# Placement of the v-normalisation finishing step among the gated C-mixer work items of the first half

A Trainium2 kernel in Tile, reviewed for correctness before it was run.

## The reference

~~~python
import jax, jax.numpy as jnp
from jax import lax
import numpy as np
D_MODEL = 1024
BATCH = 1
SEQ = 512
DEPTH = 2
DEC_BATCH = 8
DEC_SEQ = 1
PAST_LEN = 4096
PAGE_SIZE = 128
EXPAND = 2
D_A = D_MODEL
D_B = D_MODEL
D_AB = D_A + D_B
CONV_A_WIDTH = 31
CONV_B_WIDTH = 3
D_C = EXPAND * D_MODEL
N_C_HEADS = 8
C_HEAD_DIM = D_C // N_C_HEADS
CHUNK = 128
N_EVEN = (DEPTH + 1) // 2
N_ODD = DEPTH // 2
AB_SPLITS = (D_A, 2 * D_A, 2 * D_A + D_B, 2 * D_A + 2 * D_B, 2 * D_A + 3 * D_B)
AB_IN = 2 * D_A + 3 * D_B + D_AB
C_IN = 3 * D_C
DEEPNORM_ALPHA = (2 * DEPTH) ** 0.25
DEEPNORM_BETA = (8 * DEPTH) ** -0.25
LN_EPS = 1e-5
kernel_name = "hybrid_conformer_shortconv_chunkgmlp_decode_step"
def layer_norm(x, g, b):
    xf = x.astype(jnp.float32)
    mu = jnp.mean(xf, axis=-1, keepdims=True)
    var = jnp.mean(jnp.square(xf - mu), axis=-1, keepdims=True)
    y = (xf - mu) * lax.rsqrt(var + LN_EPS) * g.astype(jnp.float32) + b.astype(jnp.float32)
    return y.astype(x.dtype)
def causal_dwconv(x, buf, w, bias):
    width = w.shape[0]
    xp = jnp.concatenate([buf.astype(x.dtype), x], axis=1)
    y = lax.conv_general_dilated(
        xp, w[:, None, :].astype(x.dtype), window_strides=(1,), padding='VALID',
        dimension_numbers=('NWC', 'WIO', 'NWC'), feature_group_count=x.shape[-1])
    if bias is not None:
        y = y + bias.astype(x.dtype)
    return y, xp[:, xp.shape[1] - (width - 1):]
def ab_mixer(x, buf_a, buf_b, w_in, conv_a_w, conv_a_b, norm_a_g, norm_a_b, conv_b_w, w_out):
    z = jnp.einsum('bld,de->ble', x, w_in)
    a_val, a_gate, b_post, c_pre, h, g = jnp.split(z, AB_SPLITS, axis=-1)
    a = a_val * jax.nn.sigmoid(a_gate)
    a, new_a = causal_dwconv(a, buf_a, conv_a_w, conv_a_b)
    a = jax.nn.silu(layer_norm(a, norm_a_g, norm_a_b))
    s, new_b = causal_dwconv(c_pre * h, buf_b, conv_b_w, None)
    bo = b_post * s
    y = jnp.concatenate([a, bo], axis=-1) * jax.nn.silu(g)
    return jnp.einsum('ble,ed->bld', y, w_out), new_a, new_b
def c_mixer(x, w_in, w_s, b_s, norm_v_g, norm_v_b, w_out):
    z = jnp.einsum('bld,de->ble', x, w_in)
    u, v, g = jnp.split(z, (D_C, 2 * D_C), axis=-1)
    u = jax.nn.gelu(u)
    v = layer_norm(jax.nn.gelu(v), norm_v_g, norm_v_b)
    bsz, seq = v.shape[0], v.shape[1]
    n_chunks = -(-seq // CHUNK)
    pad = n_chunks * CHUNK - seq
    vc = jnp.pad(v, ((0, 0), (0, pad), (0, 0))).reshape(bsz, n_chunks, CHUNK, N_C_HEADS, C_HEAD_DIM)
    w_causal = w_s * jnp.tril(jnp.ones((CHUNK, CHUNK), w_s.dtype))
    mix = jnp.einsum('hts,bnshd->bnthd', w_causal, vc) + jnp.transpose(b_s)[None, None, :, :, None]
    mix = mix.reshape(bsz, n_chunks * CHUNK, D_C)[:, :seq]
    y = u * mix * jax.nn.silu(g)
    return jnp.einsum('ble,ed->bld', y, w_out), v
def setup_inputs(seed: int = 0) -> dict:
    key = jax.random.key(seed)
    ks = jax.random.split(key, 20)
    f32 = jnp.float32
    nrm = lambda k, shape, s: jax.random.normal(k, shape, f32) * s
    return {
        "x_prompt": nrm(ks[0], (BATCH, SEQ, D_MODEL), 1.0),
        "x_sample": nrm(ks[1], (DEC_BATCH, DEC_SEQ, D_MODEL), 1.0),
        "cache_conv_a": nrm(ks[2], (N_EVEN, DEC_BATCH, CONV_A_WIDTH - 1, D_A), 0.5),
        "cache_conv_b": nrm(ks[3], (N_EVEN, DEC_BATCH, CONV_B_WIDTH - 1, D_B), 1.0),
        "w_in_ab": nrm(ks[4], (N_EVEN, D_MODEL, AB_IN), D_MODEL ** -0.5),
        "conv_a_w": nrm(ks[5], (N_EVEN, CONV_A_WIDTH, D_A), CONV_A_WIDTH ** -0.5),
        "conv_a_b": nrm(ks[6], (N_EVEN, D_A), 0.02),
        "norm_a_g": 1.0 + nrm(ks[7], (N_EVEN, D_A), 0.05),
        "norm_a_b": nrm(ks[8], (N_EVEN, D_A), 0.02),
        "conv_b_w": nrm(ks[9], (N_EVEN, CONV_B_WIDTH, D_B), CONV_B_WIDTH ** -0.5),
        "w_out_ab": nrm(ks[10], (N_EVEN, D_AB, D_MODEL), DEEPNORM_BETA * D_AB ** -0.5),
        "w_in_c": nrm(ks[11], (N_ODD, D_MODEL, C_IN), D_MODEL ** -0.5),
        "w_s_c": nrm(ks[12], (N_ODD, N_C_HEADS, CHUNK, CHUNK), CHUNK ** -0.5),
        "b_s_c": 1.0 + nrm(ks[13], (N_ODD, N_C_HEADS, CHUNK), 0.1),
        "norm_v_g": 1.0 + nrm(ks[14], (N_ODD, D_C), 0.05),
        "norm_v_b": nrm(ks[15], (N_ODD, D_C), 0.02),
        "w_out_c": nrm(ks[16], (N_ODD, D_C, D_MODEL), DEEPNORM_BETA * D_C ** -0.5),
        "ln_g": 1.0 + nrm(ks[17], (DEPTH, D_MODEL), 0.05),
        "ln_b": nrm(ks[18], (DEPTH, D_MODEL), 0.02),
    }
def reference(x_prompt, x_sample, cache_conv_a, cache_conv_b, w_in_ab, conv_a_w, conv_a_b,
              norm_a_g, norm_a_b, conv_b_w, w_out_ab, w_in_c, w_s_c, b_s_c, norm_v_g, norm_v_b,
              w_out_c, ln_g, ln_b):
    xp, xs = x_prompt, x_sample
    bp = x_prompt.shape[0]
    conv_a_p, conv_a_s, conv_b_p, conv_b_s, v_c_s = [], [], [], [], []
    for l in range(DEPTH):
        if l % 2 == 0:
            e = l // 2
            params = (w_in_ab[e], conv_a_w[e], conv_a_b[e], norm_a_g[e], norm_a_b[e], conv_b_w[e], w_out_ab[e])
            zero_a = jnp.zeros((bp, CONV_A_WIDTH - 1, D_A), xp.dtype)
            zero_b = jnp.zeros((bp, CONV_B_WIDTH - 1, D_B), xp.dtype)
            out_p, na_p, nb_p = ab_mixer(xp, zero_a, zero_b, *params)
            out_s, na_s, nb_s = ab_mixer(xs, cache_conv_a[e], cache_conv_b[e], *params)
            conv_a_p.append(na_p); conv_b_p.append(nb_p)
            conv_a_s.append(na_s); conv_b_s.append(nb_s)
        else:
            o = l // 2
            params = (w_in_c[o], w_s_c[o], b_s_c[o], norm_v_g[o], norm_v_b[o], w_out_c[o])
            out_p, _ = c_mixer(xp, *params)
            out_s, v_s = c_mixer(xs, *params)
            v_c_s.append(v_s)
        xp = layer_norm(DEEPNORM_ALPHA * xp + out_p, ln_g[l], ln_b[l])
        xs = layer_norm(DEEPNORM_ALPHA * xs + out_s, ln_g[l], ln_b[l])
    return (xp, xs, jnp.stack(conv_a_p), jnp.stack(conv_a_s), jnp.stack(conv_b_p),
            jnp.stack(conv_b_s), jnp.stack(v_c_s))
_drawn_inputs = setup_inputs
def setup_inputs(seed=0):
    import zlib
    import numpy as np
    out = dict(_drawn_inputs(seed))
    spreads = {}
    factors = {'conv_a_b': 8.0, 'norm_a_g': 8.0, 'norm_a_b': 31.193, 'b_s_c': 3.692, 'norm_v_b': 2.752}
    for name, (base, spread) in spreads.items():
        noise = np.random.default_rng([zlib.crc32(name.encode()), seed]).standard_normal(out[name].shape)
        drawn = base * np.exp(spread * noise) if base else spread * noise
        out[name] = __import__('jax').numpy.asarray(drawn.astype(out[name].dtype))
    for name, factor in factors.items():
        out[name] = (out[name] * factor).astype(out[name].dtype)
    return out
~~~

## The kernel before

This version passed the check below.

~~~python
import math
from contextlib import ExitStack
import concourse.bass as bass
import concourse.tile as tile
from concourse import mybir
from concourse._compat import with_exitstack
from concourse.masks import make_identity
F32 = mybir.dt.float32
F32R = mybir.dt.float32r
BF16 = mybir.dt.bfloat16
AF = mybir.ActivationFunctionType
ALU = mybir.AluOpType
AX = mybir.AxisListType
P = 128
D = 1024
E2 = 2048
SEQ = 512
NS = 8
T = SEQ + NS
TH = T // 2
KT = 8
WA = 31
WB = 3
PADA = WA - 1
PADB = WB - 1
NH = 8
NC = 4
ALPHA = 4.0 ** 0.25
EPS = 1e-5
PA_W = 0
PA_B = 31
PA_G = 32
PA_BB = 33
PB_W = 34
LN0_G, LN0_B, LN1_G, LN1_B = 37, 38, 39, 40
NPA = 41
WSLOTS = 12
NRAW = 4
AHEAD = 10
VPAIRS = (10, 13)
FORMS_AT = (4, 5, 6, 7)
V_FINISH = 1
def _plan(text):
    return [(t[0], *map(int, t[1:])) for t in text.split()]
PLAN = (
    _plan("u01 u2 g01 g2 u34 u5 g34 g5 u67 g6 g7"),
    _plan("u01 u2 g01 g2 u34 u5 g34 g5 u67 g6 g7"),
)
CUT = 260
NWARM = 28
DVE_BIAS = (5, 7)
@with_exitstack
def decoder_kernel(
    ctx: ExitStack,
    tc: tile.TileContext,
    xT: bass.AP,
    w0: bass.AP,
    wu: bass.AP,
    cache_a: bass.AP,
    cache_b: bass.AP,
    pa_in: bass.AP,
    pv_in: bass.AP,
    wsT_in: bass.AP,
    bs_in: bass.AP,
    ws00_in: bass.AP,
    y_out: bass.AP,
    cap_out: bass.AP,
    cas_out: bass.AP,
    cbp_out: bass.AP,
    cbs_out: bass.AP,
    vs_out: bass.AP,
):
    nc = tc.nc
    const = ctx.enter_context(tc.tile_pool(name="const", bufs=1))
    slots = ctx.enter_context(tc.tile_pool(name="slots", bufs=1))
    wpool = ctx.enter_context(tc.tile_pool(name="wpool", bufs=1))
    tpool = ctx.enter_context(tc.tile_pool(name="tpool", bufs=1))
    tiny = ctx.enter_context(tc.tile_pool(name="tiny", bufs=1))
    cps = ctx.enter_context(tc.tile_pool(name="cps", bufs=2, space=bass.MemoryType.PSUM))
    zps = ctx.enter_context(tc.tile_pool(name="zps", bufs=2, space=bass.MemoryType.PSUM))
    mps = ctx.enter_context(tc.tile_pool(name="mps", bufs=2, space=bass.MemoryType.PSUM))
    spill = ctx.enter_context(tc.tile_pool(name="spill", bufs=1, space=bass.MemoryType.DRAM))
    def xs_slot(dt, name):
        return slots.tile([P, T], dt, tag="X", name=name, bufs=16)
    def y_slot(dt, name, n=T):
        return slots.tile([P, n], dt, tag="Y", name=name, bufs=17)
    def r_slot(name, dt=F32, shape=(P, T)):
        return slots.tile(list(shape), dt, tag="R", name=name, bufs=16)
    def tmp(name):
        return tpool.tile([P, T], F32, tag="T", name=name, bufs=7)
    def btmp(name):
        return tpool.tile([P, T], F32, tag="B", name=name, bufs=4)
    def zt(name):
        return zps.tile([P, 2, 512], F32, tag="z", name=name)
    def mt(name):
        return mps.tile([P, 512], F32, tag="m", name=name)
    def zh(z):
        return z[:, :, :TH]
    def two(t):
        return t.rearrange("p (a b) -> p a b", a=2)
    def hs(h):
        return slice(h * TH, (h + 1) * TH)
    def w_slot(name, shape=(P, KT, P), tag="W"):
        return wpool.tile(list(shape), F32R, tag=tag, name=name, bufs={"W": WSLOTS, "M": 3, "raw": NRAW}[tag])
    def load_raw(n):
        raw = wpool.tile([P, KT, P], F32, tag="raw", name=f"raw_{n}", bufs=NRAW)
        nc.sync.dma_start(raw, wu[n - 2])
        return raw
    class Chain:
        def __init__(self):
            self.last = None
        def add(self, make):
            if self.last is None:
                self.last = make().ins
            else:
                with tc.issue_after(self.last):
                    ins = make().ins
                self.last = ins
    casts = Chain()
    def high(out, src, n):
        if n >= 72 + min(VPAIRS, default=16):
            casts.add(lambda: nc.scalar.copy(out, src))
        else:
            nc.scalar.copy(out, src)
    def parts(n, raw, tags=("W", "W"), kind="w"):
        hi = w_slot(f"{kind}hi_{n}", tag=tags[0])
        high(hi, raw, n)
        lo = w_slot(f"{kind}lo_{n}", tag=tags[1])
        if n in BY_DMA and kind == "w":
            nc.scalar.mul(lo, raw, -1.0)
            nc.gpsimd.dma_start(lo, wu[n - 2], accum_op=ALU.add)
        else:
            nc.vector.tensor_tensor(lo, raw, hi.bitcast(F32), op=ALU.subtract)
        return hi, lo
    def load_unit(n):
        return parts(n, load_raw(n), EXTRA.get(n, ("W", "W")))
    def load_pair(n1, n2):
        r1, r2 = load_raw(n1), load_raw(n2)
        w = {}
        def part(key, src, n):
            t = w_slot(f"w{key}_{n1}", (P, 2, 4, P))
            high(t[:, 0], src, n)
            nc.vector.tensor_tensor(t[:, 1], src, t[:, 0].bitcast(F32), op=ALU.subtract)
            w[key] = lambda k: (t[:, 0, k], t[:, 1, k])
        part("a11", r1[:, :4], n1)
        nc.vector.tensor_tensor(r2[:, :4], r2[:, :4], r2[:, 4:], op=ALU.add)
        part("s1", r2[:, :4], n2)
        part("a12", r1[:, 4:], n1)
        nc.vector.tensor_tensor(r1[:, :4], r1[:, :4], r2[:, :4], op=ALU.add)
        part("s2", r1[:, :4], n1)
        part("a22", r2[:, 4:], n2)
        nc.vector.tensor_tensor(r2[:, 4:], r1[:, :4], r2[:, 4:], op=ALU.subtract)
        part("s3", r2[:, 4:], n2)
        nc.vector.tensor_tensor(r1[:, 4:], r1[:, 4:], r1[:, :4], op=ALU.add)
        part("s4", r1[:, 4:], n1)
        return w
    BY_DMA = set(range(10, 50)) | set(range(72, 78))
    EXTRA = {}
    for base in (64, 128):
        EXTRA[base + 6] = ("M", "M")
        EXTRA[base + 7] = ("M", "raw")
    JOBS = [(n,) for n in range(2, 72)]
    v = 0
    while v < 16:
        JOBS += [(72 + v, 73 + v)] if v in VPAIRS else [(72 + v,)]
        v += 2 if v in VPAIRS else 1
    def c_unit(half, tag, i):
        return 88 + 24 * half + 8 * (i // 4) + (0 if tag == "u" else 4) + i % 4
    for half in range(2):
        JOBS += [tuple(c_unit(half, tag, i) for i in ii) for tag, *ii in PLAN[half]]
        JOBS += [(88 + 24 * half + n,) for n in range(16, 24)]
    place = {job: j for j, job in enumerate(JOBS)}
    loaded = []
    def need(*job):
        j = place[job]
        ahead = lambda: sum(2 if len(q) == 1 else 7 for q in JOBS[j + 1 : len(loaded)])
        while len(loaded) < len(JOBS) and (len(loaded) <= j or ahead() < AHEAD):
            q = JOBS[len(loaded)]
            loaded.append(load_unit(*q) if len(q) == 1 else load_pair(*q))
        return loaded[j]
    def unit(n):
        return need(n)
    def mm(ps, w, ah, al, c):
        hi, lo = w
        for k in range(KT):
            for j, (a, b) in enumerate(((hi, ah), (lo, ah), (hi, al))):
                nc.tensor.matmul(
                    ps,
                    a[:, k, :],
                    b[k][:, c],
                    start=(k == 0 and j == 0),
                    stop=(k == KT - 1 and j == 2),
                )
    def halves(z):
        return [z[:, h, :] for h in range(2)]
    def mm2(z, w, ah, al, ks=range(KT)):
        hi, lo = w
        for k in ks:
            for h in range(2):
                for j, (a, b) in enumerate(((hi, ah), (lo, ah), (hi, al))):
                    nc.tensor.matmul(
                        z[h][:, :TH],
                        a[:, k, :],
                        b[k][:, hs(h)],
                        start=(k == 0 and j == 0),
                        stop=(k == KT - 1 and j == 2),
                    )
    warm = const.tile([P, P], BF16, name="warm")
    nc.vector.memset(warm, 1.0)
    wps = mt("warm")
    for j in range(NWARM):
        nc.tensor.matmul(wps[:, :P], warm, warm, start=True, stop=True)
    xh, xl = [], []
    w0h, w0l = [], []
    zg = zt("z_first")
    z0 = [[zg[:, j, :] for j in range(2)]]
    z0.append([cps.tile([P, SEQ], F32, tag="cv", name=f"z_first{j}") for j in range(2)])
    for k in range(KT):
        x = tmp(f"x_{k}")
        if k % 4 == 0:
            raw = wpool.tile([P, 4, 2, P], F32, tag="raw", name=f"raw_s{k}", bufs=NRAW)
            w0h.append(wpool.tile([P, 4, 2, P], F32R, tag="W", name=f"whi_s{k}", bufs=WSLOTS))
            w0l.append(wpool.tile([P, 4, 2, P], F32R, tag="W", name=f"wlo_s{k}", bufs=WSLOTS))
        q, j = k // 4, k % 4
        nc.sync.dma_start(raw[:, j], w0[:, k])
        cuts = 2 if k == 0 else 1
        for cut in range(cuts):
            c = slice(cut * T // cuts, (cut + 1) * T // cuts)
            nc.sync.dma_start(x[:, c], xT[:, k, c])
        h = xs_slot(F32R, f"xh_{k}")
        lo = xs_slot(F32R, f"xl_{k}")
        if k == 0:
            nc.vector.tensor_copy(w0h[q][:, j], raw[:, j])
        else:
            nc.scalar.copy(w0h[q][:, j], raw[:, j])
        nc.vector.tensor_tensor(w0l[q][:, j], raw[:, j], w0h[q][:, j].bitcast(F32), op=ALU.subtract)
        for cut in range(cuts):
            c = slice(cut * T // cuts, (cut + 1) * T // cuts)
            nc.scalar.copy(h[:, c], x[:, c])
            nc.vector.tensor_tensor(lo[:, c], x[:, c], h[:, c].bitcast(F32), op=ALU.subtract)
        xh.append(h)
        xl.append(lo)
        for m, (a, b) in enumerate(((w0h, xh), (w0l, xh), (w0h, xl))):
            for e in range(2):
                for hf in range(2):
                    nc.tensor.matmul(
                        z0[e][hf][:, :TH],
                        a[q][:, j, e, :],
                        b[k][:, hs(hf)],
                        start=(k == 0 and m == 0),
                        stop=(k == KT - 1 and m == 2),
                    )
    loaded.append(load_unit(2))
    pa = const.tile([P, KT, NPA], F32, name="pa")
    nc.sync.dma_start(pa, pa_in)
    ones_r = const.tile([P, P], F32R, name="ones_r")
    ones_d = ones_r.bitcast(F32)
    nc.gpsimd.memset(ones_d, 1.0 / D)
    ones_h = const.tile([P, P], F32, name="ones_h")
    nc.gpsimd.memset(ones_h, 2.0 / D)
    ident = const.tile([P, P], F32, name="ident")
    make_identity(nc, ident)
    eps = const.tile([P, 1], F32, name="eps")
    nc.gpsimd.memset(eps, EPS)
    neg_half = const.tile([P, NS], F32, name="neg_half")
    nc.gpsimd.memset(neg_half, -0.5)
    loaded.extend(load_unit(m) for m in range(3, 7))
    xs = []
    for j in range(2):
        t = wpool.tile([P, 4, NS, WA], F32, tag="M", name=f"xs_{j}", bufs=3)
        nc.sync.dma_start(t, cache_a[:, 4 * j : 4 * j + 4])
        xs.append(t)
    xb = tiny.tile([P, KT, NS, WB], F32, name="xb")
    nc.sync.dma_start(xb, cache_b)
    pv = const.tile([P, 2 * KT, 2], F32, name="pv")
    nc.sync.dma_start(pv, pv_in)
    ws00 = const.tile([P, NH], F32, name="ws00")
    nc.sync.dma_start(ws00, ws00_in)
    cA, sB = [], []
    apads, chs = [], []
    BG = 100000
    def one(j, name):
        if j % 2:
            return zt(name)[:, 0, :]
        return cps.tile([P, SEQ], F32, tag="cv", name=name)
    def soon():
        return tc.high_priority(3000)
    def background():
        return tc.high_priority(-BG)
    def conv_pair(pair):
        with background():
            acc = {}
            for i in pair:
                acc[i] = cps.tile([P, SEQ], F32, tag="cv", name=f"acc_{i}")
                nc.scalar.mul(acc[i], apads[i][:, 0:SEQ], pa[:, i, PA_W : PA_W + 1])
            for j in range(1, WA):
                for i in pair:
                    nc.vector.scalar_tensor_tensor(
                        acc[i],
                        apads[i][:, j : j + SEQ],
                        pa[:, i, PA_W + j : PA_W + j + 1],
                        acc[i],
                        op0=ALU.mult,
                        op1=ALU.add,
                    )
            for i in pair:
                nc.scalar.activation(
                    cA[i][:, :SEQ], acc[i], AF.Identity, bias=pa[:, i, PA_B : PA_B + 1]
                )
    n = 0
    for i in range(KT):
        if i == 0:
            z = zg
        else:
            z = zt(f"z_gate{i}")
            mm2(halves(z), unit(n), xh, xl)
        n += 1
        sg = tmp(f"sg_{i}")
        nc.scalar.activation(two(sg), zh(z), AF.Sigmoid)
        if i > 0:
            z = zt(f"z_val{i}")
            mm2(halves(z), unit(n), xh, xl)
        n += 1
        ap = y_slot(F32, f"apad_{i}", PADA + T)
        apads.append(ap)
        nc.gpsimd.memset(ap[:, :PADA], 0.0)
        if i == 0:
            for h in range(2):
                nc.vector.tensor_tensor(
                    ap[:, PADA + h * TH : PADA + (h + 1) * TH], z0[1][h][:, :TH], sg[:, hs(h)], op=ALU.mult
                )
        else:
            nc.vector.tensor_tensor(two(ap[:, PADA:]), zh(z), two(sg), op=ALU.mult)
        nc.gpsimd.tensor_copy(xs[i // 4][:, i % 4, :, PADA], ap[:, PADA + SEQ :])
        nc.gpsimd.dma_start(cap_out[:, i, :], ap[:, SEQ : SEQ + PADA])
        cA.append(r_slot(f"cA_{i}"))
        if i % 2 == 1:
            conv_pair((i - 1, i))
        z = zt(f"z_c{i}")
        mm2(halves(z), unit(n), xh, xl)
        n += 1
        c = tmp(f"c_{i}")
        nc.scalar.copy(two(c), zh(z))
        z = zt(f"z_h{i}")
        mm2(halves(z), unit(n), xh, xl)
        n += 1
        ch = y_slot(F32, f"ch_{i}", PADB + T)
        chs.append(ch)
        nc.gpsimd.memset(ch[:, :PADB], 0.0)
        nc.vector.tensor_tensor(two(ch[:, PADB:]), zh(z), two(c), op=ALU.mult)
        nc.gpsimd.tensor_copy(xb[:, i, :, PADB], ch[:, PADB + SEQ :])
        nc.gpsimd.dma_start(cbp_out[:, i, :], ch[:, SEQ : SEQ + PADB])
        s = r_slot(f"sB_{i}")
        sB.append(s)
        nc.scalar.mul(s[:, :SEQ], ch[:, 0:SEQ], pa[:, i, PB_W : PB_W + 1])
        for j in range(1, WB):
            nc.vector.scalar_tensor_tensor(
                s[:, :SEQ],
                ch[:, j : j + SEQ],
                pa[:, i, PB_W + j : PB_W + j + 1],
                s[:, :SEQ],
                op0=ALU.mult,
                op1=ALU.add,
            )
    nc.gpsimd.dma_start(cbs_out, xb)
    prodb = btmp("prodb")[:, : KT * NS * WB].rearrange("p (a b c) -> p a b c", a=KT, b=NS)
    nc.vector.tensor_tensor(
        prodb,
        xb,
        pa[:, :, None, PB_W : PB_W + WB].to_broadcast([P, KT, NS, WB]),
        op=ALU.mult,
    )
    sbs = tiny.tile([P, KT, NS], F32, name="sbs")
    nc.vector.tensor_reduce(sbs, prodb, axis=AX.X, op=ALU.add)
    for i in range(KT):
        nc.scalar.copy(sB[i][:, SEQ:], sbs[:, i, :])
    with background():
        for j in range(2):
            nc.gpsimd.dma_start(cas_out[:, 4 * j : 4 * j + 4], xs[j])
            proda = wpool.tile([P, 4, NS, WA], F32, tag="M", name=f"proda_{j}", bufs=3)
            nc.vector.tensor_tensor(
                proda,
                xs[j],
                pa[:, 4 * j : 4 * j + 4, None, PA_W : PA_W + WA].to_broadcast([P, 4, NS, WA]),
                op=ALU.mult,
            )
            cas = tiny.tile([P, 4, NS], F32, name=f"cas_{j}")
            nc.vector.tensor_reduce(cas, proda, axis=AX.X, op=ALU.add)
            for i in range(4 * j, 4 * j + 4):
                nc.scalar.activation(
                    cA[i][:, SEQ:], cas[:, i - 4 * j, :], AF.Identity, bias=pa[:, i, PA_B : PA_B + 1]
                )
    def mean_of(m, src, name):
        both = tpool.tile([P, T], F32R, tag="B", name=f"parts_{name}", bufs=4)
        nn = src.shape[-1]
        hi, lo = both[:, :nn], both[:, TH : TH + nn]
        nc.scalar.copy(hi, src)
        nc.vector.tensor_tensor(lo, src, hi.bitcast(F32), op=ALU.subtract)
        nc.tensor.matmul(m, ones_r, hi, start=True, stop=False)
        nc.tensor.matmul(m, ones_r, lo, start=False, stop=True)
    def col_stats(dst, src, func, bias=0.0):
        for h in range(2):
            m = mt("st")
            mean_of(m[:, :TH], src[:, hs(h)], f"col_{h}")
            nc.scalar.activation(dst[:, hs(h)], m[:, :TH], func, bias=bias)
    for i in range(KT):
        z = zt(f"z_post{i}")
        mm2(halves(z), unit(n), xh, xl)
        n += 1
        nc.vector.tensor_tensor(two(sB[i]), zh(z), two(sB[i]), op=ALU.mult)
    def split_y(i, g, other, tag, parts):
        h = y_slot(F32R, f"yh_{tag}{i}")
        lo = y_slot(F32R, f"yl_{tag}{i}")
        for j in range(parts):
            c = slice(j * T // parts, (j + 1) * T // parts)
            nc.vector.tensor_tensor(g[:, c], g[:, c], other[:, c], op=ALU.mult)
            nc.scalar.copy(h[:, c], g[:, c])
            nc.vector.tensor_tensor(lo[:, c], g[:, c], h[:, c].bitcast(F32), op=ALU.subtract)
        yh.append(h)
        yl.append(lo)
    def gated(br, tag):
        nonlocal n
        for i in range(KT):
            z = zt(f"z_g{tag}{i}")
            mm2(halves(z), unit(n), xh, xl)
            n += 1
            g = tmp(f"silu_{tag}{i}")
            if i == KT - 1:
                for h in range(2):
                    nc.scalar.activation(g[:, hs(h)], z[:, h, :TH], AF.Silu)
            else:
                nc.scalar.activation(two(g), zh(z), AF.Silu)
            split_y(i, g, br[i], tag, 2 if i == KT - 1 else 1)
    def norm_a():
        ssq = None
        tot = btmp("tot_a")
        nc.vector.tensor_tensor(tot, cA[0], cA[1], op=ALU.add)
        for i in range(2, KT):
            nc.vector.tensor_tensor(tot, tot, cA[i], op=ALU.add)
        mean = btmp("mean_a")
        col_stats(mean, tot, AF.Copy)
        for i in range(KT):
            nc.vector.tensor_tensor(cA[i], cA[i], mean, op=ALU.subtract)
            sq = btmp(f"sq_a{i}")
            nc.scalar.activation(sq, cA[i], AF.Square)
            if ssq is None:
                ssq = sq
            else:
                nc.vector.tensor_tensor(ssq, ssq, sq, op=ALU.add)
        rstd = btmp("rstd_a")
        col_stats(rstd, ssq, AF.Sqrt, bias=eps)
        nc.vector.reciprocal(rstd, rstd)
        for i in range(KT):
            nc.vector.tensor_tensor(cA[i], cA[i], rstd, op=ALU.mult)
            nc.scalar.activation(
                cA[i],
                cA[i],
                AF.Silu,
                scale=pa[:, i, PA_G : PA_G + 1],
                bias=pa[:, i, PA_BB : PA_BB + 1],
            )
    yh, yl = [], []
    gated(sB, "b")
    norm_a()
    res = []
    for d in range(KT):
        xr = tmp(f"xr_{d}")
        nc.sync.dma_start(xr, xT[:, d, :])
        r = r_slot(f"r_{d}")
        if d == 2:
            z = [cps.tile([P, SEQ], F32, tag="cv", name=f"z_o{d}{h}") for h in range(2)]
            mm2(z, unit(n), yh, yl)
            for h in range(2):
                nc.vector.scalar_tensor_tensor(
                    r[:, hs(h)], xr[:, hs(h)], ALPHA, z[h][:, :TH], op0=ALU.mult, op1=ALU.add
                )
        else:
            z = zt(f"z_o{d}")
            mm2(halves(z), unit(n), yh, yl)
            nc.vector.scalar_tensor_tensor(two(r), two(xr), ALPHA, zh(z), op0=ALU.mult, op1=ALU.add)
        n += 1
        res.append(r)
    yh, yl = [], []
    gated(cA, "a")
    def out_part(base, c0, c1, yh, yl, res, lnc, done, last=False, pool_sub=()):
        c = slice(c0, c1)
        nn = c1 - c0
        key = f"{base}_{c0}"
        tot = ssq = tot2 = None
        fold = KT - 1 if last else KT
        for d in range(KT):
            zb = one(d, f"z_p{key}_{d}")[:, :nn]
            mm(zb, unit(base + d), yh, yl, c)
            r = res[d][:, c]
            with soon():
                nc.vector.tensor_tensor(r, zb, r, op=ALU.add)
            if d == 1:
                tot = btmp(f"tot_{key}")[:, :nn]
                nc.vector.tensor_tensor(tot, res[0][:, c], r, op=ALU.add)
            elif d in (2, 3):
                nc.vector.tensor_tensor(tot, tot, r, op=ALU.add)
            if d < 3:
                continue
            if d == 3:
                sh = mt(f"shift_{key}")
                nc.tensor.matmul(sh[:, :nn], ones_h, tot, start=True, stop=True)
                for e in (4, 5, 0, 1, 2, 3, 6, 7):
                    nc.vector.tensor_tensor(res[e][:, c], res[e][:, c], sh[:, :nn], op=ALU.subtract)
            for e in range(4) if d == 3 else (d,):
                sq = tmp(f"sq_{key}_{e}")[:, :nn]
                nc.scalar.activation(sq, res[e][:, c], AF.Square)
                if e == 0:
                    ssq = sq
                elif e < fold:
                    nc.vector.tensor_tensor(ssq, ssq, sq, op=ALU.add)
            if d == 5:
                tot2 = btmp(f"tot2_{key}")[:, :nn]
                nc.vector.tensor_tensor(tot2, res[4][:, c], r, op=ALU.add)
            elif 5 < d < fold:
                nc.vector.tensor_tensor(tot2, tot2, r, op=ALU.add)
        def norm():
            m = mt(f"mean_{key}")
            q = mt(f"sqs_{key}")
            if last:
                nc.tensor.matmul(m[:, :nn], ones_d, tot2, start=True, stop=False)
                nc.tensor.matmul(m[:, :nn], ones_d, res[7][:, c], start=False, stop=True)
                nc.tensor.matmul(q[:, :nn], ones_d, ssq, start=True, stop=False)
                nc.tensor.matmul(q[:, :nn], ones_d, sq, start=False, stop=True)
            else:
                mean_of(m[:, :nn], tot2, f"tot_{key}")
                mean_of(q[:, :nn], ssq, f"ssq_{key}")
            msq = btmp(f"msq_{key}")[:, :nn]
            nc.scalar.activation(msq, m[:, :nn], AF.Square)
            if pool_sub:
                ms = btmp(f"ms_{key}")[:, :nn]
                nc.scalar.copy(ms, m[:, :nn])
            rstd = btmp(f"rstd_{key}")[:, :nn]
            with soon():
                nc.vector.tensor_tensor(rstd, q[:, :nn], msq, op=ALU.subtract)
                nc.scalar.activation(rstd, rstd, AF.Sqrt, bias=eps)
                nc.vector.reciprocal(rstd, rstd)
            for d in range(KT):
                r = res[d][:, c]
                if d in pool_sub:
                    nc.gpsimd.tensor_tensor(r, r, ms, op=ALU.subtract)
                else:
                    nc.vector.tensor_tensor(r, r, m[:, :nn], op=ALU.subtract)
            for d in range(KT):
                r = res[d][:, c]
                g = pa[:, d, lnc : lnc + 1]
                bias = pa[:, d, lnc + 1 : lnc + 2]
                if last:
                    if d % 4 == 0:
                        out = wpool.tile([P, 4, nn], F32, tag="raw", name=f"out_{d}", bufs=NRAW)
                    o = out[:, d % 4, :]
                    nc.vector.tensor_tensor(r, r, rstd, op=ALU.mult)
                    if d in DVE_BIAS:
                        nc.vector.tensor_scalar(o, r, g, bias, op0=ALU.mult, op1=ALU.add)
                    else:
                        nc.scalar.activation(o, r, AF.Identity, scale=g, bias=bias)
                    if d % 2 == 1:
                        e = d % 4
                        nc.sync.dma_start(y_out[:, d - 1 : d + 1, c], out[:, e - 1 : e + 1, :])
                    continue
                nc.vector.tensor_tensor(r, r, rstd, op=ALU.mult)
                nc.scalar.activation(r, r, AF.Identity, scale=g, bias=bias)
                done(d, c0, c1)
        return norm
    x1h = [None] * KT
    x1l = [None] * KT
    last_act = [None]
    def split_x1(d, c0, c1):
        c = slice(c0, c1)
        if c0 == 0:
            x1h[d] = xs_slot(F32R, f"x1h_{d}")
            x1l[d] = xs_slot(F32R, f"x1l_{d}")
        last_act[0] = nc.scalar.copy(x1h[d][:, c], res[d][:, c]).ins
        nc.vector.tensor_tensor(
            x1l[d][:, c], res[d][:, c], x1h[d][:, c].bitcast(F32), op=ALU.subtract
        )
    out_part(n, 0, TH, yh, yl, res, LN0_G, split_x1)()
    out_part(n, TH, T, yh, yl, res, LN0_G, split_x1)()
    n += KT
    NV = 2 * KT
    NVF = 6
    vt = [None] * NV
    vtok = [None] * NV
    vs = tiny.tile([P, NV, NS], F32, name="vs")
    stats = y_slot(F32, "stats", NC * NV * 6).rearrange("p (a b c) -> p a b c", a=NC, b=NV)
    def v_tok(i):
        nc.gpsimd.tensor_copy(vs[:, i, :], vt[i][:, SEQ:])
        m = mt(f"vt_{i}")
        for c in range(NC):
            nc.tensor.transpose(m[:, c * P : (c + 1) * P], vt[i][:, c * P : (c + 1) * P], ident)
        t = tmp(f"vtok_{i}")[:, :SEQ]
        nc.scalar.copy(t, m)
        for c in range(NC):
            nc.vector.bn_stats(stats[:, c, i, :], t[:, c * P : (c + 1) * P])
        vtok[i] = spill.tile([P, SEQ], F32, name=f"vd_{i}")
        nc.gpsimd.dma_start(vtok[i], t)
    xf = [[None] * 4 for _ in range(4)]
    def x_forms(k):
        b11, b12 = res[k][:, hs(0)], res[k][:, hs(1)]
        b21, b22 = res[k + 4][:, hs(0)], res[k + 4][:, hs(1)]
        full = [tmp(f"xf_{k}_{j}") for j in range(2)]
        f = [full[j // 2][:, hs(j % 2)] for j in range(4)]
        nc.vector.tensor_tensor(f[0], b11, b12, op=ALU.subtract)
        nc.vector.scalar_tensor_tensor(f[1], f[0], -1.0, b22, op0=ALU.mult, op1=ALU.subtract)
        nc.vector.tensor_tensor(f[2], b22, b12, op=ALU.subtract)
        nc.vector.scalar_tensor_tensor(f[3], f[1], -1.0, b21, op0=ALU.mult, op1=ALU.subtract)
        for j in range(4):
            t = r_slot(f"xf{j}_{k}", F32R, (P, 2, TH))
            nc.scalar.copy(t[:, 0], f[j])
            nc.vector.tensor_tensor(t[:, 1], f[j], t[:, 0].bitcast(F32), op=ALU.subtract)
            xf[j][k] = t
    def product(ps, a, b, first=False):
        for k in range(4):
            (ah, al), (bh, bl) = a(k), b(k)
            for j, (p, q) in enumerate(((ah, bh), (al, bh), (ah, bl))):
                nc.tensor.matmul(
                    ps, p, q, start=(first and k == 0 and j == 0), stop=(k == 3 and j == 2),
                    skip_group_check=True,
                )
    class Seven:
        def __init__(self, key, job, c1, c2):
            self.key, self.job, self.c1, self.c2 = key, job, c1, c2
        def x(self, half, h):
            return lambda k: (x1h[4 * half + k][:, hs(h)], x1l[4 * half + k][:, hs(h)])
        def f(self, j):
            return lambda k: (xf[j - 1][k][:, 0], xf[j - 1][k][:, 1])
        def copy(self, out, src):
            with soon():
                nc.scalar.copy(out, src)
        def add(self, out, src):
            with soon():
                nc.vector.tensor_tensor(out, out, src, op=ALU.add)
        def p1(self):
            self.w = need(*self.job)
            z = zt(f"z_{self.key}")
            self.b1, self.b2 = z[:, 0, :TH], z[:, 1, :TH]
            product(self.b1, self.w["a11"], self.x(0, 0), True)
            self.copy(self.c1[:, hs(0)], self.b1)
        def p5(self):
            product(self.b2, self.w["s1"], self.f(1), True)
        def p2(self):
            b3 = cps.tile([P, SEQ], F32, tag="cv", name=f"z_{self.key}_2")[:, :TH]
            product(b3, self.w["a12"], self.x(1, 0), True)
            self.add(self.c1[:, hs(0)], b3)
        def p6(self):
            product(self.b1, self.w["s2"], self.f(2))
            self.copy(self.c1[:, hs(1)], self.b1)
        def p7(self):
            product(self.b1, self.w["s3"], self.f(3))
            self.copy(self.c2[:, hs(1)], self.b1)
            self.add(self.c2[:, hs(1)], self.b2)
        def p4(self):
            product(self.b1, self.w["a22"], self.f(4))
            self.copy(self.c2[:, hs(0)], self.b1)
        def p3(self):
            product(self.b2, self.w["s4"], self.x(1, 1))
            self.add(self.c1[:, hs(1)], self.b2)
        def steps(self):
            self.p1()
            self.p5()
            self.p2()
            self.p6()
            yield
            self.p7()
            yield
            self.p4()
            self.p3()
    for i in range(NVF):
        z = one(i, f"z_v{i}_0")[:, :TH]
        mm(z, unit(n + i), x1h, x1l, hs(0))
        vt[i] = y_slot(F32, f"v_{i}")
        with soon():
            nc.scalar.copy(vt[i][:, hs(0)], z)
    for i in range(NVF):
        z = one(i, f"z_v{i}_1")[:, :TH]
        mm(z, unit(n + i), x1h, x1l, hs(1))
        t = vt[i]
        with tc.issue_after(last_act[0]):
            nc.scalar.activation(t[:, hs(0)], t[:, hs(0)], AF.Gelu_apprx_tanh)
        nc.scalar.activation(t[:, hs(1)], z, AF.Gelu_apprx_tanh)
        if i > 0:
            v_tok(i - 1)
        if i in FORMS_AT:
            x_forms(FORMS_AT.index(i))
    wt = wpool.tile([P, NH, P], F32, tag="M", name="wt", bufs=3)
    nc.gpsimd.dma_start(wt, wsT_in)
    bs = wpool.tile([P, NH, P], F32, tag="M", name="bs", bufs=3)
    nc.gpsimd.dma_start(bs, bs_in)
    nc.gpsimd.affine_select(
        wt, wt, pattern=[[0, NH], [1, P]], compare_op=ALU.is_ge, fill=0.0, base=0, channel_multiplier=-1
    )
    wth, wtl = [], []
    for j in range(2):
        w = wt[:, 4 * j : 4 * j + 4, :].rearrange("p a b -> p (a b)")
        wth.append(y_slot(F32R, f"wth_{j}", SEQ))
        wtl.append(y_slot(F32R, f"wtl_{j}", SEQ))
        nc.gpsimd.tensor_copy(wth[j], w)
        nc.gpsimd.tensor_tensor(wtl[j], w, wth[j].bitcast(F32), op=ALU.subtract)
    flight = [iter(()), lambda: None]
    def stop(last=False):
        for _ in flight[0]:
            if not last:
                return
    waiting = [NVF - 1]
    def tok():
        if waiting:
            v_tok(waiting.pop(0))
    def v_gelu(i, src, sign=1.0):
        nc.scalar.activation(two(vt[i]), src, AF.Gelu_apprx_tanh, scale=sign)
        waiting.append(i)
    i = NVF
    while i < NV:
        pair = i in VPAIRS
        if pair:
            for j in range(2):
                vt[i + j] = y_slot(F32, f"v_{i + j}")
            flight[0] = Seven(f"v{i}", (n + i, n + i + 1), vt[i], vt[i + 1]).steps()
            stop()
            tok()
            i += 2
            if i == NV:
                break
        z = zt(f"z_v{i}")
        for j in range(2):
            mm2(halves(z), unit(n + i), x1h, x1l, range(4 * j, 4 * j + 4))
            stop(j == 1)
            tok()
        if pair:
            v_gelu(i - 2, two(vt[i - 2]))
            v_gelu(i - 1, two(vt[i - 1]), -1.0)
        vt[i] = y_slot(F32, f"v_{i}")
        v_gelu(i, zh(z))
        if i in FORMS_AT:
            x_forms(FORMS_AT.index(i))
        i += 1
    if NV - 2 in VPAIRS:
        def last_v():
            v_gelu(NV - 2, two(vt[NV - 2]))
            v_gelu(NV - 1, two(vt[NV - 1]), -1.0)
        flight[1] = last_v
    n += NV
    mv = tiny.tile([P, NC, 2], F32, name="mv")
    rs = tiny.tile([P, NC], F32, name="rs")
    nmr = tiny.tile([P, NC], F32, name="nmr")
    mixs = tiny.tile([P, NV, NS], F32, name="mixs")
    rowsum = wpool.tile([P, NH, P], F32, tag="M", name="rowsum", bufs=3)
    def v_finish():
        while waiting:
            tok()
        for c in range(NC):
            nc.vector.bn_aggr(mv[:, c, :], stats[:, c, :, :].rearrange("p a b -> p (a b)"))
        nc.vector.tensor_scalar_add(rs, mv[:, :, 1], EPS)
        nc.gpsimd.tensor_tensor(rs, rs, neg_half[:, :NC], op=ALU.pow)
        nc.vector.scalar_tensor_tensor(nmr, mv[:, :, 0], -1.0, rs, op0=ALU.mult, op1=ALU.mult)
        for j in range(2):
            m = mt(f"rows_{j}")
            nc.tensor.matmul(m, ones_r, wth[j], start=True, stop=False)
            nc.tensor.matmul(m, ones_r, wtl[j], start=False, stop=True)
            nc.scalar.mul(
                rowsum[:, 4 * j : 4 * j + 4, :].rearrange("p a b -> p (a b)"), m, float(D)
            )
        ssum = tiny.tile([P, NS], F32, name="ssum")
        nc.vector.tensor_reduce(ssum, vs.rearrange("p a b -> p b a"), axis=AX.X, op=ALU.add)
        m = mt("vs_mean")
        nc.tensor.matmul(m[:, :NS], ones_d, ssum, start=True, stop=True)
        smean = tiny.tile([P, NS], F32, name="smean")
        nc.vector.tensor_scalar_mul(smean, m[:, :NS], 0.5)
        bc = lambda t: t[:, None, :].to_broadcast([P, NV, NS])
        nc.vector.tensor_tensor(vs, vs, bc(smean), op=ALU.subtract)
        vq = mixs
        nc.vector.tensor_tensor(vq, vs, vs, op=ALU.mult)
        qsum = tiny.tile([P, NS], F32, name="qsum")
        nc.vector.tensor_reduce(qsum, vq.rearrange("p a b -> p b a"), axis=AX.X, op=ALU.add)
        m = mt("vs_var")
        nc.tensor.matmul(m[:, :NS], ones_d, qsum, start=True, stop=True)
        srs = tiny.tile([P, NS], F32, name="srs")
        nc.vector.tensor_scalar(srs, m[:, :NS], 0.5, EPS, op0=ALU.mult, op1=ALU.add)
        nc.gpsimd.tensor_tensor(srs, srs, neg_half, op=ALU.pow)
        nc.vector.tensor_tensor(vs, vs, bc(srs), op=ALU.mult)
        pb = lambda j: pv[:, :, j : j + 1].to_broadcast([P, NV, NS])
        nc.vector.tensor_tensor(vs, vs, pb(0), op=ALU.mult)
        nc.vector.tensor_tensor(vs, vs, pb(1), op=ALU.add)
        nc.gpsimd.dma_start(vs_out, vs)
        four = lambda t: t.rearrange("p (a c) b -> p a c b", c=2)
        nc.vector.tensor_tensor(
            four(mixs), four(vs), ws00[:, :, None, None].to_broadcast([P, NH, 2, NS]), op=ALU.mult
        )
        nc.vector.tensor_tensor(
            four(mixs), four(mixs), bs[:, :, None, 0:1].to_broadcast([P, NH, 2, NS]), op=ALU.add
        )
    def fetch(i):
        t = tmp(f"vback_{i}")[:, :SEQ]
        nc.sync.dma_start(t, vtok[i])
        for c in range(NC):
            b = t[:, c * P : (c + 1) * P]
            if c < 2:
                nc.vector.tensor_scalar(
                    b, b, mv[:, c, 0:1], rs[:, c : c + 1], op0=ALU.subtract, op1=ALU.mult
                )
            else:
                nc.scalar.activation(
                    b, b, AF.Identity, scale=rs[:, c : c + 1], bias=nmr[:, c : c + 1]
                )
        return t
    def mix_unit(i, back):
        h = i // 2
        cm = tpool.tile([P, P], F32, tag="cm", name=f"cm_{i}", bufs=2)
        nc.vector.scalar_tensor_tensor(
            cm, rowsum[:, h, :], pv[:, i, 1:2], bs[:, h, :], op0=ALU.mult, op1=ALU.add
        )
        m = mt(f"mix_{i}")
        for c in range(NC):
            nc.tensor.matmul(
                m[:, c * P : (c + 1) * P], back[:, c * P : (c + 1) * P], wt[:, h, :], start=True, stop=True
            )
        t = tmp(f"mix_{i}")
        nc.vector.scalar_tensor_tensor(
            t[:, :SEQ].rearrange("p (c t) -> p c t", c=NC),
            m.rearrange("p (c t) -> p c t", c=NC),
            pv[:, i, 0:1],
            cm[:, None, :].to_broadcast([P, NC, P]),
            op0=ALU.mult,
            op1=ALU.add,
        )
        nc.gpsimd.tensor_copy(t[:, SEQ:], mixs[:, i, :])
        return t
    back = {}
    def finish(i, u, g):
        nc.vector.tensor_tensor(u, u, g, op=ALU.mult)
        split_y(i, u, mix_unit(i, back[i]), "c", 1)
    funcs = Chain()
    def follow():
        then, flight[1] = flight[1], lambda: None
        then()
    us = {}
    def gated(tag, i, t):
        if tag == "u":
            us[i] = t
        else:
            finish(i, us.pop(i), t)
    def c_item(half, k):
        tag, *idx = PLAN[half][k]
        ii = [8 * half + i for i in idx]
        job = tuple(c_unit(half, tag, i) for i in idx)
        func = {"u": AF.Gelu_apprx_tanh, "g": AF.Silu}[tag]
        if tag == "g":
            back.update((i, fetch(i)) for i in ii)
        ts = [{"u": btmp, "g": tmp}[tag](f"{tag}_{i}") for i in ii]
        def ends():
            for t, sign in zip(ts, (1.0, -1.0)):
                funcs.add(lambda: nc.scalar.activation(t, t, func, scale=sign))
            for i, t in zip(ii, ts):
                gated(tag, i, t)
        if len(job) == 2:
            stop(True)
            follow()
            flight[:] = [Seven(f"{tag}{ii[0]}", job, *ts).steps(), ends]
            stop()
            return
        z = zt(f"z_{tag}{ii[0]}")
        for j in range(2):
            mm2(halves(z), unit(*job), x1h, x1l, range(4 * j, 4 * j + 4))
            stop(j == 1)
        with soon():
            last = nc.scalar.copy(two(ts[0]), zh(z)).ins
        with tc.issue_after(last):
            follow()
            ends()
    def c_half(half):
        for k in range(len(PLAN[half])):
            c_item(half, k)
            if half == 0 and k == V_FINISH:
                v_finish()
        stop(True)
        follow()
    yh, yl = [], []
    c_half(0)
    r1 = []
    for d in range(KT):
        z = zt(f"z_q{d}")
        mm2(halves(z), unit(104 + d), yh, yl)
        r = tmp(f"r1_{d}")
        nc.vector.scalar_tensor_tensor(
            two(r), two(x1h[d].bitcast(F32)), ALPHA, zh(z), op0=ALU.mult, op1=ALU.add
        )
        nc.vector.scalar_tensor_tensor(
            r, x1l[d].bitcast(F32), ALPHA, r, op0=ALU.mult, op1=ALU.add
        )
        t = spill.tile([P, T], F32, name=f"rd_{d}")
        nc.gpsimd.dma_start(t, r)
        r1.append(t)
    yh, yl = [], []
    c_half(1)
    res = []
    for d in range(KT):
        r = r_slot(f"r2_{d}")
        nc.sync.dma_start(r, r1[d])
        res.append(r)
    n = 128
    def store(d, c0, c1):
        nc.sync.dma_start(y_out[:, d, c0:c1], res[d][:, c0:c1])
    out_part(n, 0, CUT, yh, yl, res, LN1_G, store, pool_sub=range(KT))()
    out_part(n, CUT, T, yh, yl, res, LN1_G, store, last=True, pool_sub=(3, 4, 5, 6, 7))()
def _units(w, e0, e1):
    w = w[:, e0:e1]
    n = (e1 - e0) // P
    return w.reshape(KT, P, n, P).transpose(2, 1, 0, 3)
def _chan(a, n):
    a = a.reshape(a.shape[:-1] + (n, P))
    k = a.ndim
    return a.transpose((k - 1, k - 2) + tuple(range(k - 2)))
def kernel(**inputs):
    import numpy as np
    import concourse.bacc as bacc
    from concourse.bass_utils import run_bass_kernel_spmd
    a = {k: np.asarray(v) for k, v in inputs.items()}
    x = np.concatenate([a["x_prompt"][0], a["x_sample"][:, 0]], axis=0)
    xT = _chan(x, KT)
    wab, woab = a["w_in_ab"][0], a["w_out_ab"][0]
    wc, woc = a["w_in_c"][0], a["w_out_c"][0]
    val, gate = _units(wab, 0, D), _units(wab, D, 2 * D)
    post, pre = _units(wab, 2 * D, 3 * D), _units(wab, 3 * D, 4 * D)
    hh, ga, gb = _units(wab, 4 * D, 5 * D), _units(wab, 5 * D, 6 * D), _units(wab, 6 * D, 7 * D)
    first = np.stack([gate, val, pre, hh], axis=1).reshape(4 * KT, P, KT, P)
    u, v, g = _units(wc, 0, E2), _units(wc, E2, 2 * E2), _units(wc, 2 * E2, 3 * E2)
    parts = [first, post, gb, _units(woab[D:], 0, D), ga, _units(woab[:D], 0, D), v]
    for half in range(2):
        for q in range(2):
            s = slice(8 * half + 4 * q, 8 * half + 4 * q + 4)
            parts += [u[s], g[s]]
        parts.append(_units(woc[half * D : (half + 1) * D], 0, D))
    wu = np.concatenate(parts, axis=0)
    w0 = wu[:2].transpose(1, 2, 0, 3)
    ca = _chan(a["cache_conv_a"][0], KT)
    ca = np.concatenate([ca, np.zeros(ca.shape[:3] + (1,), ca.dtype)], axis=3)
    cb = _chan(a["cache_conv_b"][0], KT)
    cb = np.concatenate([cb, np.zeros(cb.shape[:3] + (1,), cb.dtype)], axis=3)
    pa = np.concatenate(
        [
            a["conv_a_w"][0],
            a["conv_a_b"],
            a["norm_a_g"],
            a["norm_a_b"],
            a["conv_b_w"][0],
            a["ln_g"][0:1],
            a["ln_b"][0:1],
            a["ln_g"][1:2],
            a["ln_b"][1:2],
        ],
        axis=0,
    )
    pa = _chan(pa, KT)
    pv = _chan(np.concatenate([a["norm_v_g"], a["norm_v_b"]], axis=0), 2 * KT)
    wsT = a["w_s_c"][0].transpose(2, 0, 1)
    bs = np.broadcast_to(a["b_s_c"][0][None], (P, NH, P))
    ws00 = np.broadcast_to(a["w_s_c"][0][:, 0, 0][None], (P, NH))
    ins = {
        "xT": xT, "w0": w0, "wu": wu[2:], "cache_a": ca, "cache_b": cb, "pa": pa, "pv": pv,
        "wsT": wsT, "bs": bs, "ws00": ws00,
    }
    outs = {
        "y": (P, KT, T),
        "cap": (P, KT, PADA),
        "cas": (P, KT, NS, WA),
        "cbp": (P, KT, PADB),
        "cbs": (P, KT, NS, WB),
        "vs": (P, 2 * KT, NS),
    }
    nc = bacc.Bacc("TRN2", target_bir_lowering=False, num_devices=1)
    arrays, args = {}, []
    for name, arr in ins.items():
        arr = np.ascontiguousarray(arr)
        arrays[f"in_{name}"] = arr
        args.append(nc.dram_tensor(f"in_{name}", arr.shape, F32, kind="ExternalInput").ap())
    for name, shape in outs.items():
        args.append(nc.dram_tensor(f"out_{name}", shape, F32, kind="ExternalOutput").ap())
    with tile.TileContext(nc, schedule_with_timeline_sim=True) as tc:
        decoder_kernel(tc, *args)
    r = run_bass_kernel_spmd(nc, [arrays], core_ids=[0]).results[0]
    y = r["out_y"].transpose(2, 1, 0).reshape(T, D)
    back = lambda t, w: t.transpose(2, 3, 1, 0).reshape(NS, w, D)
    return (
        y[None, :SEQ],
        y[SEQ:, None, :],
        r["out_cap"].transpose(2, 1, 0).reshape(1, 1, PADA, D),
        back(r["out_cas"], WA)[None, :, 1:],
        r["out_cbp"].transpose(2, 1, 0).reshape(1, 1, PADB, D),
        back(r["out_cbs"], WB)[None, :, 1:],
        r["out_vs"].transpose(2, 1, 0).reshape(1, NS, 1, E2),
    )
~~~

## The change

The kernel runs the whole two-layer decode step in one launch. In the C mixer it spills transposed v tiles to DRAM while batch-norm statistics accumulate, and `v_finish` later turns those statistics into mean and rstd, normalises the sample rows and builds the row sums. The change moves `v_finish` one work item later in the first half's plan, from `V_FINISH = 1` to `V_FINISH = 2`. Its transposes, vector work and small matmuls then fall behind the first seven-product pair of `g` units, whose activation and gating are deferred to the next item anyway, so the tensor engine has dense matmul work sooner.

~~~diff
--- before.py
+++ after.py
@@ -38,9 +38,9 @@
 NRAW = 4
 AHEAD = 10
 VPAIRS = (10, 13)
 FORMS_AT = (4, 5, 6, 7)
-V_FINISH = 1
+V_FINISH = 2
 def _plan(text):
     return [(t[0], *map(int, t[1:])) for t in text.split()]
 PLAN = (
     _plan("u01 u2 g01 g2 u34 u5 g34 g5 u67 g6 g7"),
~~~

## The check

The check is the build for the chip, then a run in the instruction-level simulator with its race detector on. The run must end, and the outputs must be finite and agree with the reference within bounds. The ways it can end:

A. it passes
B. a data race: two accesses to the same memory (SBUF, PSUM or DRAM) that nothing orders, a PSUM bank conflict among them
C. a semaphore race: a wait that different increments can meet, or an increment or clear that is not ordered with a wait and can change what the wait sees
D. deadlock or hang: instructions wait on each other for ever, whether the build finds the cycle, the simulator stops, or the run times out
E. NaN or inf turns up in an output or on the way
F. wrong values: finite, but they differ from the reference by more than the check allows
G. a read of memory that was never written or still holds another tile's data, or an access out of bounds
H. the build refuses the kernel: no space, an operand or instruction that the hardware rules do not allow, or a check of the builder such as low-precision accumulation
I. the chip stops the program with an error

## The review, before the run

The only edit is the constant tested in `if half == 0 and k == V_FINISH: v_finish()`. What matters is which work items are now emitted before `v_finish`, and what they read.

**Order of items.** `PLAN[0]` starts `u01 u2 g01 g2`, so k=0 is u01, k=1 is u2, k=2 is g01 and k=3 is g2. Before the change `v_finish` ran after u2 and ahead of every `g` item. Now it runs after `c_item(0, 2)`, which is g01.

**What g01 reads.** In `c_item` the tag is "g", so `back.update((i, fetch(i)) for i in ii)` runs at once for i = 0 and 1; `update` drains the generator immediately. Each `fetch` loads `vtok[i]` and normalises four column blocks:
- c = 0, 1: `nc.vector.tensor_scalar` with `mv[:, c, 0:1]` and `rs[:, c : c + 1]`.
- c = 2, 3: `nc.scalar.activation` with `scale=rs[:, c : c + 1], bias=nmr[:, c : c + 1]`.

That is eight instructions with sixteen [P,1] operands from `mv`, `rs` and `nmr`. These operands are real per-partition memory reads; the Trainium skill's "VectorE: DVE Perf Modes" page says so for scalar operands.

**Who writes them.** `mv` is written only by `bn_aggr`, `rs` only by `tensor_scalar_add` and the `pow`, and `nmr` only by the `scalar_tensor_tensor`. All of these are inside `v_finish`. The three `tiny.tile(...)` calls before it write nothing.

**Can scheduling rescue it?** No. Dependencies follow the order of the code. The fetch reads have no earlier writer to wait for, and the later writes are ordered behind them as write-after-read. Nothing moves `bn_aggr` ahead. The tiles are also first read before their first write, which is when a tile gets its slot. If storage were assigned anyway, it would be never-written bytes holding NaN.

**Deferred part of g01, safe.** `ends` is held in `flight` and runs from `follow()` in item g2, after `v_finish`. So `mix_unit(0)` and `mix_unit(1)` see a written `rowsum` and `mixs`. The deferral covers gating only, not `fetch`.

**Spilled tiles, safe.** `vtok[0]` and `vtok[1]` were produced early in the v loop. By this count `waiting` holds 13, 14 and 15 on entry to the C phase, and `v_finish` drains them before `bn_aggr`, so all 16 groups of `stats` are present.

**Slots of tag T, safe.** The early fetch has no recorded wait on `mv`, so no cycle forms through these slots.

**PSUM, safe.** The open pair uses `zps` and `cps`. `v_finish` uses `mps` through `mt`. They do not share tiles, and the accumulation flags are unchanged.

**Semaphores and engines, safe.** No manual waits exist. Operand shapes, dtypes and engine choices are unchanged from the passing version.

**Numerics.** Everything outside the first two `back` tiles computes as before. From g2 on, `fetch` comes after `v_finish`.

**Least trust:** `fetch(0)` and `fetch(1)` in item g01, reading `mv`, `rs` and `nmr` before any instruction writes them. The remaining doubt is only how it is reported: as a read of an unwritten tile, as a builder complaint about a tile without a slot, or as NaN downstream.

Chances: A 2%, B 1%, C 1%, D 8%, E 17%, F 2%, G 60%, H 8%, I 1%.

Forecast: G.

## The result

The version read memory that it had not written, or went out of bounds.

~~~text
RuntimeError: Attempt to read data for sbuf tensor mv_6434 (id: 571) accessed memory that's uninitialized
~~~

## The repair

A later version passed the same check. Against the failing version:

~~~diff
--- before.py
+++ after.py
@@ -37,9 +37,9 @@
 WSLOTS = 12
 NRAW = 4
 AHEAD = 10
-VPAIRS = (10, 13)
-FORMS_AT = (4, 5, 6, 7)
-V_FINISH = 2
+VPAIRS = (7, 10, 13)
+FORMS_AT = (3, 4, 5, 6)
+V_FINISH = 1
 def _plan(text):
     return [(t[0], *map(int, t[1:])) for t in text.split()]
 PLAN = (
~~~

## Why

**The fault.** The changed constant is tested at the end of each trip of `for k in range(len(PLAN[half]))`, by `if half == 0 and k == V_FINISH: v_finish()`. The first half's plan starts `u01 u2 g01 g2`, so k = 2 is g01. With `V_FINISH = 2`, `c_item(0, 2)` runs before `v_finish`.

For a `g` item, `c_item` runs `back.update((i, fetch(i)) for i in ii)` immediately. With `idx` = 0 and 1 and half 0, that calls `fetch(0)` and `fetch(1)`. After its DMA load, each fetch emits four normalising instructions:
- for c = 0 and 1, `b, b, mv[:, c, 0:1], rs[:, c : c + 1], op0=ALU.subtract, op1=ALU.mult` on the vector engine;
- for c = 2 and 3, `scale=rs[:, c : c + 1], bias=nmr[:, c : c + 1]` on the scalar engine.

The only writers stand inside `v_finish`. `bn_aggr(mv[:, c, :], ...)` writes `mv`, `tensor_scalar_add(rs, ...)` and the `pow` write `rs`, and the `scalar_tensor_tensor` writes `nmr`. The lines `mv = tiny.tile(...)`, `rs = tiny.tile(...)` and `nmr = tiny.tile(...)` write nothing.

In code order, eight instructions therefore read the statistics before anything fills them. Tile orders accesses by that order. A read of a tile with no earlier writer has no write of that tile to wait for, and the later `bn_aggr` is ordered behind it. No missing wait is involved: the dependency points the wrong way.

The message names `mv_6434` as uninitialized. Of the instructions emitted before `bn_aggr`, only the c = 0 and c = 1 branch of `fetch` reads `mv`, so the message comes from one of those four. Which of the four it was is not shown.

**The repair.** `V_FINISH = 1` cures the fault. `v_finish` then runs after u2 (k = 1), and g01's fetches come after the writers, so the recorded dependency is write then read.

The version before the change settles this. It differs from the failing one only in this constant, and it passed. Setting the constant back by itself is therefore enough, and it restores the right order rather than silencing the check.

`VPAIRS = (7, 10, 13)` and `FORMS_AT = (3, 4, 5, 6)` have nothing to do with the fault. They add a seven-product pair at v units 7 and 8 and build the x forms one unit earlier. The second follows from the first: a pair starting at 7 needs all four forms by the end of trip i = 6. With the old list the form at 7 would be skipped, because the loop steps from 7 to 9 before the `FORMS_AT` test. Neither line writes `mv`, `rs` or `nmr`, or moves `v_finish` against `fetch`.

**Not settled.** The run stopped at the first refused read, so the matching early reads of `rs` and `nmr` follow from the code only. Moving the pair's `fetch` calls after `v_finish` while keeping `V_FINISH = 2` would also restore the order; that is not run.

## On a chip

Yes, by the code: units 0 and 1 of v (head 0, prompt tokens) would be normalised with whatever bytes the slots of `mv`, `rs` and `nmr` held, and the wrong mix would pass through the output projection into the prompt rows of `y_out`. Nothing in the code would stop the chip, and no chip run is shown.

## The review in hindsight

The review was right in both letter and cause. The deciding step was to map the constant onto the plan, "k=2 is g01", and then to see that `back.update(...)` drains its generator at once, so "The deferral covers gating only, not `fetch`". A reader who took all of g01 as deferred through `flight` would have passed the version.

It also listed the only writers of `mv`, `rs` and `nmr` and asked whether scheduling could rescue the order. It correctly answered that the later writes fall behind the reads.

It left open how the fault would be reported, including a builder complaint about a tile read before its first write. The run answers this: it ended in a refused read that names `mv` as uninitialized, not in a complaint about a missing slot and not in a reported NaN. There is no real flaw in the argument.

## What to carry to other kernels

When a step that produces statistics or other small operands is moved along a list of work items, write out which item each index names and list every reader of the step's outputs in the items it now follows. Separate what an item emits at once from what it defers through closures or generators, because what is emitted at once stays ahead of the producer, and a deferred part follows the producer only if it is resumed after it. Automatic dependency tracking follows code order, so a read emitted before its only writer gets no wait on that writer and reads bytes that the tile's writer has not yet filled. Check the [P,1] scale, bias and scalar operands as well as the large tensors.
